# A change to a kernel

A Trainium2 kernel in Tile. Each change is traced through the code before it is run; then its result is given, and at the end why.

## The inputs

From the reference program:

~~~python
D_MODEL = 1024
BATCH = 1
SEQ = 1024
DEPTH = 1
N_HEADS = 8
N_KV_HEADS = 2
HEAD_DIM = 64
ATTN_WIDTH = N_HEADS * HEAD_DIM
KV_WIDTH = N_KV_HEADS * HEAD_DIM
WINDOW = 128
ATTN_BLOCK = 128
CONV_CH = 512
CONV_WIDTH = 31
Q_END = ATTN_WIDTH
K_END = Q_END + KV_WIDTH
V_END = K_END + KV_WIDTH
CONV_END = V_END + 2 * CONV_CH
IN_WIDTH = CONV_END + 2 * D_MODEL
N_EXPERTS = 32
TOP_K = 4
D_EXPERT = D_MODEL
SWIGLU_ALPHA = 1.702
SWIGLU_LIMIT = 7.0
MOE_BLOCK = 128
LN_EPS = 1e-5
DEEPNORM_ALPHA = (2 * DEPTH) ** 0.25
DEEPNORM_BETA = (8 * DEPTH) ** -0.25
kernel_name = "hybrid_swa_sink_conformer_moe_deepnorm"
_drawn_inputs = setup_inputs
def setup_inputs(seed: int = 0) -> dict:
    key = jax.random.key(seed)
    ks = jax.random.split(key, 24)
    def nrm(k, shape, scale):
        return jax.random.normal(k, shape, jnp.float32) * scale
    x = nrm(ks[0], (BATCH, SEQ, D_MODEL), 1.0)
    col_scale = jnp.ones((IN_WIDTH,), jnp.float32).at[K_END:V_END].set(DEEPNORM_BETA)
    w_in = nrm(ks[1], (DEPTH, D_MODEL, IN_WIDTH), D_MODEL ** -0.5) * col_scale
    b_in = nrm(ks[2], (DEPTH, IN_WIDTH), 0.02)
    attn_sinks = nrm(ks[3], (DEPTH, N_HEADS), 0.5)
    w_attn_br = nrm(ks[4], (DEPTH, ATTN_WIDTH, D_MODEL), ATTN_WIDTH ** -0.5 * DEEPNORM_BETA)
    conv_w = nrm(ks[5], (DEPTH, CONV_WIDTH, CONV_CH), CONV_WIDTH ** -0.5)
    conv_b = nrm(ks[6], (DEPTH, CONV_CH), 0.02)
    conv_ln_g = 1.0 + nrm(ks[7], (DEPTH, CONV_CH), 0.02)
    conv_ln_b = nrm(ks[8], (DEPTH, CONV_CH), 0.02)
    w_conv_br = nrm(ks[9], (DEPTH, CONV_CH, D_MODEL), CONV_CH ** -0.5 * DEEPNORM_BETA)
    b_conv_br = nrm(ks[10], (DEPTH, D_MODEL), 0.02)
    w_o = nrm(ks[11], (DEPTH, D_MODEL, D_MODEL), D_MODEL ** -0.5 * DEEPNORM_BETA)
    ln1_g = 1.0 + nrm(ks[12], (DEPTH, D_MODEL), 0.02)
    ln1_b = nrm(ks[13], (DEPTH, D_MODEL), 0.02)
    w_router = nrm(ks[14], (DEPTH, D_MODEL, N_EXPERTS), D_MODEL ** -0.5)
    b_router = nrm(ks[15], (DEPTH, N_EXPERTS), 0.01)
    w_up = nrm(ks[16], (DEPTH, N_EXPERTS, D_MODEL, 2 * D_EXPERT), D_MODEL ** -0.5)
    b_up = nrm(ks[17], (DEPTH, N_EXPERTS, 2 * D_EXPERT), 0.02)
    w_down = nrm(ks[18], (DEPTH, N_EXPERTS, D_EXPERT, D_MODEL), D_EXPERT ** -0.5 * DEEPNORM_BETA)
    b_down = nrm(ks[19], (DEPTH, N_EXPERTS, D_MODEL), 0.02)
    ln2_g = 1.0 + nrm(ks[20], (DEPTH, D_MODEL), 0.02)
    ln2_b = nrm(ks[21], (DEPTH, D_MODEL), 0.02)
    return {"x": x, "w_in": w_in, "b_in": b_in, "attn_sinks": attn_sinks, "w_attn_br": w_attn_br,
            "conv_w": conv_w, "conv_b": conv_b, "conv_ln_g": conv_ln_g, "conv_ln_b": conv_ln_b,
            "w_conv_br": w_conv_br, "b_conv_br": b_conv_br, "w_o": w_o, "ln1_g": ln1_g, "ln1_b": ln1_b,
            "w_router": w_router, "b_router": b_router, "w_up": w_up, "b_up": b_up,
            "w_down": w_down, "b_down": b_down, "ln2_g": ln2_g, "ln2_b": ln2_b}
def setup_inputs(seed=0):
    import zlib
    import numpy as np
    out = dict(_drawn_inputs(seed))
    spreads = {}
    factors = {'b_in': 5.049,
     'attn_sinks': 8.0,
     'conv_b': 5.464,
     'conv_ln_g': 7.29,
     'conv_ln_b': 8.0,
     'b_conv_br': 3.73,
     'b_router': 4.316,
     'b_up': 8.0,
     'b_down': 6.532,
     'ln2_g': 2.951,
     'ln2_b': 2.749}
    for name, (base, spread) in spreads.items():
        noise = np.random.default_rng([zlib.crc32(name.encode()), seed]).standard_normal(out[name].shape)
        drawn = base * np.exp(spread * noise) if base else spread * noise
        out[name] = jnp.asarray(drawn.astype(out[name].dtype))
    for name, factor in factors.items():
        out[name] = (out[name] * factor).astype(out[name].dtype)
    return out
~~~

## The kernel

This version passes the check below. Parts that the changes do not touch are left out, as marked.

~~~python
import math
from contextlib import ExitStack
import concourse.bass as bass
import concourse.tile as tile
from concourse import mybir
from concourse.masks import make_identity
from concourse._compat import with_exitstack
F32 = mybir.dt.float32
F32R = mybir.dt.float32r
BF16 = mybir.dt.bfloat16
I32 = mybir.dt.int32
U32 = mybir.dt.uint32
AF = mybir.ActivationFunctionType
ALU = mybir.AluOpType
AX = mybir.AxisListType
PSUM = bass.MemoryType.PSUM
DRAM = bass.MemoryType.DRAM
P = 128
S = 1024
D = 1024
NB = 8
KC = 8
NE = 32
TOPK = 4
CW = 31
PAD = CW - 1
Q_END, K_END, V_END, C_END = 512, 640, 768, 1792
ALPHA = 2.0 ** 0.25
EPS = 1e-5
NEG = -1e30
LIM = 7.0
SWA = 1.702
SIGC = float(1.0 / (1.0 + math.exp(-SWA * LIM)))
NPX = 64
NRAW = 6
NSPL = 5
CAPS = [320, 288, 256, 256, 256, 256, 192, 192, 192, 160, 160, 160, 160, 128, 128, 128,
        128, 128, 128, 128, 128, 128, 96, 96, 96, 64, 64, 64, 64, 64, 64, 64]
ORDER = [v for i in range(16) for v in (i, 31 - i)]
@with_exitstack
def kernel_body(ctx: ExitStack, tc: tile.TileContext, x, w_in, b_in, attn_sinks, w_attn_br,
                              conv_w, conv_b, conv_ln_g, conv_ln_b, w_conv_br, b_conv_br, w_o, ln1_g,
                              ln1_b, w_router, b_router, w_up, b_up, w_down, b_down, ln2_g, ln2_b, out,
                              dbg=None):
    nc = tc.nc
    x, w_in, b_in = x[0], w_in[0], b_in
    w_attn_br, w_conv_br, w_o = w_attn_br[0], w_conv_br[0], w_o[0]
    conv_w, w_router = conv_w[0], w_router[0]
    w_up, b_up, w_down, b_down = w_up[0], b_up[0], w_down[0], b_down[0]
    out = out[0]
    const = ctx.enter_context(tc.tile_pool(name="const", bufs=1))
    dram = ctx.enter_context(tc.tile_pool(name="dram", bufs=1, space=DRAM))
    ident = const.tile([P, P], F32, name="ident")
    make_identity(nc, ident)
    eps_t = const.tile([P, 1], F32, name="eps_t")
    nc.vector.memset(eps_t, EPS)
    hd = dram.tile([S, D], F32, name="hd")
    yd = dram.tile([S + P, D], F32, name="yd")
    xti = dram.tile([P, 2], I32, name="xti")
    xtf = dram.tile([P, 1], F32, name="xtf")
    def split(hi, lo, src):
        nc.scalar.activation(hi, src, AF.Copy)
        nc.vector.tensor_tensor(lo, src, hi.bitcast(F32), op=ALU.subtract)
    def mm3(o, ah, al, bh, bl, start, stop):
        nc.tensor.matmul(o, ah, bh, start=start, stop=False)
        nc.tensor.matmul(o, ah, bl, start=False, stop=False)
        nc.tensor.matmul(o, al, bh, start=False, stop=stop)
    with ExitStack() as dctx:
        dn = dctx.enter_context(tc.tile_pool(name="dn", bufs=1))
        wctx = ExitStack()
        wp = wctx.enter_context(tc.tile_pool(name="wp", bufs=2))
        ps = dctx.enter_context(tc.tile_pool(name="ps", bufs=1, space=PSUM))
        def slot(tag, name, dt=F32, shape=(P, S)):
            return dn.tile(list(shape), dt, name=name, tag=tag)
        def mmps(name):
            return ps.tile([P, 512], F32, name=name, tag="mm", bufs=3)
        xin = []
        for b in range(NB):
            t = slot(f"O{b}", f"xin{b}")
            nc.sync.dma_start(t, x[b * P:(b + 1) * P, :])
            xin.append(t)
            if b == 3:
# ... lines 83 to 89 left out
                srow = const.tile([1, 8], F32, name="srow")
                nc.scalar.dma_start(srow, attn_sinks)
        pcol = const.tile([P, 50], F32, name="pcol")
# ... lines 93 to 96 left out
        cw = const.tile([P, 4, CW], F32, name="cw")
# ... lines 98 to 101 left out
        sinks = const.tile([P, 8], F32, name="sinks")
        nc.gpsimd.partition_broadcast(sinks, srow)
        XH = [slot(f"X{k}", f"xh{k}", F32R) for k in range(KC)]
        XL = [slot(f"X{8 + k}", f"xl{k}", F32R) for k in range(KC)]
# ... lines 106 to 111 left out
        def tmp(name, shape=(P, S)):
            return wp.tile(list(shape), F32, name=name, tag="tmp", bufs=4)
        def load_w(name, *cols):
            raw = wp.tile([P, KC, P], F32, name="wraw" + name, tag="wraw")
            n = P // len(cols)
            for i, c0 in enumerate(cols):
                nc.sync.dma_start(raw[:, :, i * n:(i + 1) * n], w_in[:, c0:c0 + n].rearrange("(k p) n -> p k n", p=P))
            return split_w(raw, name)
        def split_w(raw, name):
            wh = wp.tile([P, KC, P], F32R, name="wh" + name, tag="wh")
            wl = wp.tile([P, KC, P], F32R, name="wl" + name, tag="wl")
            split(wh, wl, raw)
            return wh, wl
        def proj(name, *cols):
            wh, wl = load_w(name, *cols)
            o = []
            for h in range(2):
                t = mmps(f"{name}_{h}")
                for k in range(KC):
                    sl = slice(h * 512, (h + 1) * 512)
                    mm3(t, wh[:, k, :], wl[:, k, :], XH[k][:, sl], XL[k][:, sl], k == 0, k == KC - 1)
                o.append(t)
            return o
        A = []
        for c in range(4):
            a = slot(f"A{c}", f"a{c}", shape=(P, PAD + S))
            nc.gpsimd.memset(a[:, :PAD], 0.0)
            A.append(a)
        for c in range(4):
            sg = tmp(f"sg{c}")
            o = proj(f"ug{c}", V_END + 512 + c * P)
            for h in range(2):
# ... lines 144 to 148 left out
        Q = [slot(f"Q{c}", f"q{c}") for c in range(4)]
        KZ = [slot(f"Q{4 + g}", f"kz{g}") for g in range(2)]
        V = tmp("v")
        VT = slot("Q6", "vt", shape=(P, NB, P))
        nc.gpsimd.memset(KZ[0][64:128, :], 0.0)
        nc.gpsimd.memset(KZ[1][0:64, :], 0.0)
        bq = const.tile([P, 4], F32, name="bq")
# ... lines 156 to 158 left out
        swap = const.tile([P, P], F32, name="swapm")
# ... lines 160 to 176 left out
        for h in range(2):
            t = mmps(f"vT{h}")
            for i in range(4):
                nc.tensor.transpose(t[:, i * P:(i + 1) * P], V[:, (4 * h + i) * P:(4 * h + i + 1) * P], ident)
            nc.scalar.activation(VT[:, 4 * h:4 * h + 4, :], t.rearrange("p (b d) -> p b d", b=4), AF.Copy)
        mask = const.tile([P, 2 * P], F32, name="mask")
        nc.gpsimd.memset(mask, 0.0)
# ... lines 184 to 187 left out
        PT = slot("Q7", "pT", shape=(P, 2, 512))
        OH = [slot(f"O{c}", f"oh{c}", F32R) for c in range(4)]
        OL = [slot(f"O{4 + c}", f"ol{c}", F32R) for c in range(4)]
        for b in range(NB):
            nk = 1 if b == 0 else 2
            W = nk * P
# ... lines 194 to 196 left out
            for c in range(4):
                t = ps.tile([P, 2, 256], F32, name=f"s{b}{c}", tag="s", bufs=2)
# ... lines 199 to 202 left out
            mx = wp.tile([P, 8], F32, name=f"mx{b}", tag="mx")
            nm = wp.tile([P, 8], F32, name=f"nm{b}", tag="nm")
            es = wp.tile([P, 8], F32, name=f"es{b}", tag="es")
            dsum = wp.tile([P, 8], F32, name=f"dsum{b}", tag="dsum")
# ... lines 207 to 222 left out
            ot = ps.tile([P, 512], F32, name=f"o{b}", tag="o", bufs=1)
            for kc in range(nk):
                for g in range(2):
                    pt = ps.tile([P, 512], F32, name=f"pt{b}{kc}{g}", tag="pt", bufs=2)
# ... lines 227 to 235 left out
        C = [slot(f"C{c}", f"c{c}") for c in range(4)]
# ... lines 237 to 240 left out
        onesm = const.tile([P, P], F32, name="onesm")
        nc.vector.memset(onesm, 1.0 / 512.0)
        ZH = [slot(f"A{c}", f"zh{c}", F32R) for c in range(4)]
        ZL = []
# ... lines 245 to 271 left out
        M = [slot(f"Q{c}", f"m{c}") for c in range(KC)]
        for br in range(2):
            YH, YL = (OH, OL) if br == 0 else (ZH, ZL)
            for c in range(KC):
                cs = slice(c * P, (c + 1) * P)
                gt = tmp(f"gt{br}{c}")
                o = proj(f"gt{br}{c}", C_END + br * D + c * P)
                for h in range(2):
                    nc.scalar.activation(gt[:, h * 512:(h + 1) * 512], o[h], AF.Sigmoid, bias=bin_c(14 + br * 8 + c))
                raw = wp.tile([P, 4, P], F32, name=f"rbr{br}{c}", tag="wraw")
                if br == 0:
                    for g in range(2):
                        nc.sync.dma_start(raw[g * 64:(g + 1) * 64],
                                          w_attn_br[g * 256:(g + 1) * 256, cs].rearrange("(c p) n -> p c n", p=64))
                else:
                    nc.sync.dma_start(raw, w_conv_br[:, cs].rearrange("(c p) n -> p c n", p=P))
                wh = wp.tile([P, 4, P], F32R, name=f"whb{br}{c}", tag="wh")
                wl = wp.tile([P, 4, P], F32R, name=f"wlb{br}{c}", tag="wl")
                split(wh, wl, raw)
                for h in range(2):
                    sl = slice(h * 512, (h + 1) * 512)
# ... lines 293 to 302 left out
        wp = dctx.enter_context(tc.tile_pool(name="wp2", bufs=2, reuse_waits="tile"))
        rt = ctx.enter_context(tc.tile_pool(name="rt", bufs=1, side="right", reuse_waits="tile"))
        prt = rt.tile([P, 1], F32, name="prt")
        nc.gpsimd.iota(prt, pattern=[[0, 1]], base=0, channel_multiplier=1, allow_small_or_imprecise_dtypes=True)
        iota1 = rt.tile([P, 320], F32, name="iota1")
        nc.gpsimd.iota(iota1, pattern=[[1, 320]], base=1, channel_multiplier=0, allow_small_or_imprecise_dtypes=True)
        iota0 = rt.tile([P, NE], F32, name="iota0")
        nc.gpsimd.iota(iota0, pattern=[[1, NE]], base=0, channel_multiplier=0, allow_small_or_imprecise_dtypes=True)
        rev = rt.tile([64, NE], F32, name="rev")
        nc.gpsimd.iota(rev, pattern=[[-1, NE]], base=NE - 1, channel_multiplier=0, allow_small_or_imprecise_dtypes=True)
        ecol = rt.tile([64, 1], F32, name="ecol")
        nc.gpsimd.iota(ecol, pattern=[[0, 1]], base=0, channel_multiplier=1, allow_small_or_imprecise_dtypes=True)
        nc.gpsimd.tensor_scalar(ecol[32:64], ecol[32:64], -32.0, None, op0=ALU.add)
        trash = rt.tile([P, 2], F32, name="trash")
        nc.gpsimd.tensor_scalar(trash[:, 0:1], prt, float(S), None, op0=ALU.add)
        nc.gpsimd.tensor_scalar(trash[:, 1:2], prt, -1.0, -float(S), op0=ALU.mult, op1=ALU.add)
        g32 = rt.tile([P, 1], F32, name="g32")
        g64 = rt.tile([P, 1], F32, name="g64")
# ... lines 321 to 323 left out
        before = rt.tile([P, P], BF16, name="before")
        nc.gpsimd.memset(before, 1.0)
        nc.gpsimd.affine_select(before, before, pattern=[[1, P]], compare_op=ALU.is_gt, fill=0.0, base=0,
                                channel_multiplier=-1)
        onesb = rt.tile([P, P], BF16, name="onesb")
        nc.gpsimd.memset(onesb, 1.0)
        AUX = rt.tile([P, NB, NE, 8], BF16, name="AUX")
        nc.gpsimd.tensor_copy(AUX[:, :, :, 0], prt[:, :, None].to_broadcast([P, NB, NE]))
        for b in range(NB):
            nc.gpsimd.memset(AUX[:, b, :, 1], float(b * P))
        nc.gpsimd.memset(AUX[:, :, :, 2], 1.0)
        RMP = rt.tile([P, NB, NE], F32, name="RMP")
        ids = rt.tile([1, NE], I32, name="ids")
        nxi = rt.tile([1, 1], I32, name="nxi")
        capr = rt.tile([P, NE], F32, name="capr")
# ... lines 339 to 341 left out
        LG = []
        for i, ap in enumerate((ln1_g, ln1_b)):
            row = slot(f"C{i}", f"lrow{i}", shape=(1, D))
            nc.sync.dma_start(row, ap)
            bc = slot(f"A{i}", f"lbc{i}")
            nc.gpsimd.partition_broadcast(bc, row)
            LG.append(bc)
        WH, WL = [], []
        for k in range(KC):
            raw = wp.tile([P, D], F32, name=f"wo{k}", tag="wraw")
            nc.sync.dma_start(raw, w_o[k * P:(k + 1) * P, :])
            wh, wl = slot(f"X{k}", f"woh{k}", F32R), slot(f"X{8 + k}", f"wol{k}", F32R)
            split(wh, wl, raw)
            WH.append(wh)
            WL.append(wl)
# ... lines 357 to 359 left out
        brow = wp.tile([1, NE], F32, name="brow0", tag="brow0", bufs=1)
# ... lines 361 to 365 left out
        MSK = slot("A3", "MSK", BF16, (P, NB, NE))
        CM = wp.tile([P, NB + 1, NE], BF16, name="CM", tag="CM", bufs=1)
        RGT = slot("C3", "RGT", shape=(64, NB, P))
        for b in range(NB):
            hb = slot(f"O{b % 2}", f"hb{b}")
            nc.sync.dma_start(hb, x[b * P:(b + 1) * P, :])
            mh = wp.tile([P, KC, P], F32R, name=f"mh{b}", tag="wh")
            ml = wp.tile([P, KC, P], F32R, name=f"ml{b}", tag="wl")
            for k in range(KC):
                split(mh[:, k, :], ml[:, k, :], M[k][:, b * P:(b + 1) * P])
            st = wp.tile([P, 2, 6], F32, name=f"st{b}", tag="st")
            for h in range(2):
# ... lines 378 to 381 left out
                nc.vector.scalar_tensor_tensor(hb[:, sl], hb[:, sl], ALPHA, t, op0=ALU.mult, op1=ALU.add)
                nc.vector.bn_stats(st[:, h, :], hb[:, sl])
            mv = wp.tile([P, 2], F32, name=f"mv{b}", tag="mv")
            nc.vector.bn_aggr(mv, st)
            rstd = wp.tile([P, 1], F32, name=f"rstd{b}", tag="rstd")
            nc.scalar.activation(rstd, mv[:, 1:2], AF.Sqrt, bias=eps_t)
            nc.vector.reciprocal(rstd, rstd)
            nc.vector.scalar_tensor_tensor(hb, hb, mv[:, 0:1], LG[0], op0=ALU.subtract, op1=ALU.mult)
# ... lines 390 to 394 left out
            for i in range(2):
                t = ps.tile([P, 512], F32, name=f"hTp{b}{i}", tag="s", bufs=2)
# ... lines 397 to 399 left out
            t = ps.tile([P, 512], F32, name=f"lgp{b}", tag="o", bufs=1)
            for k in range(KC):
                nc.tensor.matmul(t[:, :P], hT[:, k, :], wr[:, k, :], start=k == 0, stop=k == KC - 1)
            sm = lambda n, sh, dt=F32: wp.tile([P, *sh], dt, name=f"{n}{b}", tag=n)
# ... lines 404 to 426 left out
            t = ps.tile([P, 512], F32, name=f"rkp{b}", tag="o", bufs=1)
# ... lines 428 to 431 left out
            t = ps.tile([P, 512], F32, name=f"rgp{b}", tag="o", bufs=1)
# ... lines 433 to 435 left out
            for h in range(2):
                sl = slice(h * 512, (h + 1) * 512)
                t = ps.tile([P, 512], F32, name=f"ybd{b}{h}", tag="pt", bufs=2)
# ... lines 439 to 441 left out
        small = lambda n, sh, dt=F32: wp.tile(list(sh), dt, name=n, tag=n, bufs=1)
        cm2 = small("cm2", [P, 2, NE], BF16)
        nc.vector.tensor_copy(cm2, CM[:, NB, None, :].to_broadcast([P, 2, NE]))
        t = ps.tile([P, 512], F32, name="cnt_ps", tag="o", bufs=1)
# ... lines 446 to 452 left out
        nc.vector.scalar_tensor_tensor(kcol, ccol, float(NE), rcol, op0=ALU.mult, op1=ALU.add)
# ... lines 454 to 461 left out
        t = ps.tile([P, 512], F32, name="ids_ps", tag="o", bufs=1)
        nc.tensor.matmul(t[0:1, 0:NE], ecol[0:NE], o2[0:NE, 0:NE], start=True, stop=True)
        nc.vector.tensor_copy(ids, t[0:1, 0:NE])
        gp = small("gp", [P, NB, NE])
        for i in range(2):
            t = ps.tile([P, 4, 64], F32, name=f"perm{i}", tag="pt", bufs=2)
# ... lines 468 to 471 left out
        for i in range(3):
            nc.vector.tensor_copy(AUX[:, :, :, 3 + i], gp)
            if i < 2:
                nc.vector.tensor_tensor(gp, gp, AUX[:, :, :, 3 + i], op=ALU.subtract)
        t = ps.tile([P, 512], F32, name="scnt_ps", tag="o", bufs=1)
        bcol = small("bcol", [NE, 2, P])
# ... lines 478 to 483 left out
        nc.vector.tensor_copy(idr, t[:, NE:2 * NE])
        nx, cum, cum2 = small("nx", [P, NE]), small("cum", [P, NE]), small("cum2", [P, NE])
        nc.vector.tensor_scalar(nx, over, 0.0, None, op0=ALU.is_gt)
        for m in range(1, S // P):
            nc.vector.scalar_tensor_tensor(nx, over, float(m * P), nx, op0=ALU.is_gt, op1=ALU.add)
        nc.vector.tensor_copy(cum, nx)
        for d in (1, 2, 4, 8, 16):
            nc.vector.tensor_copy(cum2[:, :d], cum[:, :d])
# ... lines 492 to 496 left out
        nc.vector.tensor_reduce(xcol[:, 1:2], cum2, axis=AX.X, op=ALU.add)
        nc.vector.tensor_tensor(cum, cum, nx, op=ALU.subtract)
        nc.vector.scalar_tensor_tensor(cum, cum, -float(P), capr, op0=ALU.mult, op1=ALU.add)
        nc.vector.tensor_scalar(nx, iota0, xcol[:, 1:2], None, op0=ALU.is_equal)
        nc.vector.tensor_tensor(idr, idr, nx, op=ALU.mult)
        nc.vector.tensor_reduce(xcol[:, 0:1], idr, axis=AX.X, op=ALU.add)
        nc.vector.tensor_tensor(cum, cum, nx, op=ALU.mult)
        nc.vector.tensor_reduce(xcol[:, 2:3], cum, axis=AX.X, op=ALU.add)
        nc.vector.tensor_scalar(xcol[:, 1:2], xcol[:, 1:2], float(NE - 1), None, op0=ALU.min)
        nc.vector.scalar_tensor_tensor(xcol[:, 2:3], prt, float(P), xcol[:, 2:3], op0=ALU.mult, op1=ALU.add)
        xci = small("xci", [P, 2], I32)
        nc.vector.tensor_copy(xci, xcol[:, 0:2])
        nc.sync.dma_start(xti[:, :], xci)
        nc.sync.dma_start(xtf[:, :], xcol[:, 2:3])
    mo = ctx.enter_context(tc.tile_pool(name="mo", bufs=2))
    ps = ctx.enter_context(tc.tile_pool(name="mps", bufs=2, space=PSUM))
    def acc(name):
        return ps.tile([P, 512], F32, name=name, tag="acc", bufs=6)
    def trp(name):
        return ps.tile([P, 512], F32, name=name, tag="tr", bufs=2)
    def mt_(name, shape, dt=F32, bufs=2, tag=None):
        return mo.tile(list(shape), dt, name=name, tag=tag or name.split(":")[0], bufs=bufs)
    class Expert:
        def __init__(self, pfx, cap, rm_of, aux_of, ev, fast=True):
            self.pfx, self.cap, self.rm_of, self.aux_of, self.ev = pfx, cap, rm_of, aux_of, ev
            full, rest = divmod(cap, P)
            self.blocks = [(P, i * P) for i in range(full)]
            c = full * P
            for w in (64, 32):
                if rest & w:
                    self.blocks.append((w, c))
                    c += w
            self.nb = len(self.blocks)
            self.fast = fast
            self.split = fast and full > 0
            self.raw, self.hi, self.lo, self.bias = {}, {}, {}, {}
            self.xg, self.x = {}, {}
            self.act = {}
            self.aT = {}
            self.ys = {}
        def t(self, tag, name, shape, dt=F32, bufs=2):
            return mo.tile(list(shape), dt, name=f"{self.pfx}{name}", tag=tag, bufs=bufs)
        def onehot(self):
            self.oh = oh = self.t("oh", "oh", [P, NB, 3 * P], BF16, 1)
            nfull = self.cap // P * P
            for b in range(NB):
                if nfull:
                    nc.vector.tensor_scalar(oh[:, b, :nfull], iota1[:, :nfull], self.rm_of(b), None, op0=ALU.is_equal)
                for i, (w, c) in enumerate(self.blocks):
                    if w < P:
                        nc.vector.tensor_scalar(oh[:, b, i * P:(i + 1) * P].rearrange("p (r w) -> p r w", w=w),
                                                iota1[:, None, c:c + w].to_broadcast([P, P // w, w]), self.rm_of(b),
                                                None, op0=ALU.is_equal)
        def indices(self):
            nb = self.nb
            t = trp(self.pfx + "auxp")
            for i in range(nb):
                for b in range(NB):
                    nc.tensor.matmul(t[:, i * 8:i * 8 + 6], self.oh[:, b, i * P:(i + 1) * P], self.aux_of(b),
                                     start=b == 0, stop=b == NB - 1)
            m = self.t("mt", "mt", [P, 4, 8], bufs=3)
            nc.vector.tensor_copy(m[:, :nb, 0:6], t[:, :nb * 8].rearrange("p (n c) -> p n c", c=8)[:, :, 0:6])
            self.gate = self.t("gate", "gate", [P, 4], bufs=3)
            tf, sf = self.t("tf", "tf", [P, 4]), self.t("sf", "sf", [P, 4])
            self.gi, self.si = self.t("gi", "gi", [P, 4], I32, 3), self.t("si", "si", [P, 4], I32, 3)
            nc.vector.tensor_tensor(tf[:, :nb], m[:, :nb, 0], m[:, :nb, 1], op=ALU.add)
            nc.vector.tensor_copy(self.gi[:, :nb], tf[:, :nb])
            nc.vector.tensor_reduce(self.gate[:, :nb], m[:, :nb, 3:6], axis=AX.X, op=ALU.add)
            nc.vector.tensor_scalar(sf[:, :nb], m[:, :nb, 2], trash[:, 1:2], trash[:, 0:1], op0=ALU.mult, op1=ALU.add)
            nc.vector.tensor_tensor(sf[:, :nb], sf[:, :nb], tf[:, :nb], op=ALU.add)
            for i, (w, c) in enumerate(self.blocks):
                if w == P:
                    nc.vector.tensor_copy(self.si[:, i:i + 1], sf[:, i:i + 1])
                else:
                    nc.vector.tensor_scalar(self.si[:, i:i + 1], sf[:, i:i + 1], float(P // w),
                                            (g32 if w == 32 else g64), op0=ALU.mult, op1=ALU.add)
        def gather(self, i):
            w = self.blocks[i][0]
            xg = self.xg[i] = self.t("xg", f"xg{i}", [P, D], bufs=2)
            nc.gpsimd.indirect_dma_start(out=xg[:w, :], out_offset=None, in_=hd[:, :],
                                         in_offset=bass.IndirectOffsetOnAxis(ap=self.gi[:w, i:i + 1], axis=0))
        def x_T(self, i):
            w = self.blocks[i][0]
            if w == P and self.fast:
                self.x[i] = (self.t("xh", f"xh{i}", [P, KC, P], F32R, 3), self.t("xl", f"xl{i}", [P, KC, P], F32R, 3))
            else:
                self.x[i] = (self.t("xh" if w == P else f"xr{w}", f"xr{i}", [P, KC, w], bufs=3 if w == P else 2),)
            n = 4 if w == P else 8
            for k0 in range(0, KC, n):
                t = trp(f"{self.pfx}xt{i}{k0}")
                for k in range(n):
                    nc.tensor.transpose(t[:, k * w:(k + 1) * w], self.xg[i][:w, (k0 + k) * P:(k0 + k + 1) * P],
                                        ident[:w, :w])
                tv = t[:, :n * w].rearrange("p (k t) -> p k t", k=n)
                if len(self.x[i]) == 2:
                    split(self.x[i][0][:, k0:k0 + n, :], self.x[i][1][:, k0:k0 + n, :], tv)
                else:
                    nc.scalar.activation(self.x[i][0][:, k0:k0 + n, :], tv, AF.Copy)
        def load(self, s):
            ev = self.ev()
            if s < 8:
                u, kh = divmod(s, 2)
                raw = self.t("raw", f"w{s}", [P, 4, 512], bufs=NRAW)
                nc.sync.dma_start(raw, w_up[bass.ds(ev, 1), kh * 512:(kh + 1) * 512, u * 512:(u + 1) * 512]
                                  .rearrange("e (k p) n -> p (e k) n", p=P))
            else:
                pr, jp = divmod(s - 8, 2)
                raw = self.t("raw", f"w{s}", [P, 2, D], bufs=NRAW)
                nc.sync.dma_start(raw, w_down[bass.ds(ev, 1), pr * 512:(pr + 1) * 512, :]
                                  .rearrange("e (p j) n -> p (e j) n", j=4)[:, 2 * jp:2 * jp + 2, :])
            self.raw[s] = raw
        def split_w(self, s):
            if self.split:
                n = 2 if s < 8 else 1
                self.hi[s], self.lo[s] = [], []
                for h in range(2):
                    src = self.raw[s][:, h * n:(h + 1) * n, :]
                    shape = [P, n, 512 * (2 // n)]
                    hi = self.t("whi", f"h{s}{h}", shape, F32R, NSPL)
                    lo = self.t("wlo", f"l{s}{h}", shape, F32R, NSPL)
                    split(hi, lo, src)
                    self.hi[s] += [hi[:, i, :] for i in range(n)]
                    self.lo[s] += [lo[:, i, :] for i in range(n)]
        def load_bias(self, u):
            row = self.brow = self.t("brow", f"br{u}", [1, 512], bufs=2)
            nc.sync.dma_start(row, b_up[bass.ds(self.ev(), 1), u * 512:(u + 1) * 512])
        def bias_of(self, u):
            row = self.brow
            nc.gpsimd.tensor_scalar(row[:, 1::2], row[:, 1::2], 1.0, None, op0=ALU.add)
            bc = self.t("bc", f"bc{u}", [P, 512])
            nc.gpsimd.partition_broadcast(bc, row)
            for i, (w, c) in enumerate(self.blocks):
                if w == P:
                    self.bias[u, i] = bc
                else:
                    ng = P // w
                    bg = self.bias[u, i] = self.t(f"bg{w}", f"bg{u}{i}", [P, 4 * w])
                    bv = bc.rearrange("p (f g t) -> p f g t", g=ng, t=8 // ng)
                    for g in range(ng):
                        nc.gpsimd.tensor_copy(bg[g * w:(g + 1) * w, :].rearrange("p (f t) -> p f t", f=64),
                                              bv[g * w:(g + 1) * w, :, g, :])
        def mm(self, s):
            if s < 8:
                u, kh = divmod(s, 2)
                if kh == 0:
                    self.acc = [acc(f"{self.pfx}u{u}_{i}") for i in range(self.nb)]
            elif s == 8:
                self.dacc = [[acc(f"{self.pfx}d{i}{h}") for h in range(2 if w == P else 1)]
                             for i, (w, c) in enumerate(self.blocks)]
            raw, hi, lo = self.raw.pop(s), self.hi.pop(s, None), self.lo.pop(s, None)
            for kk in range(4 if s < 8 else 2):
                k = 4 * kh + kk if s < 8 else 2 * (s - 8) + kk
                st, sp = k == 0, k == KC - 1
                for i, (w, c) in enumerate(self.blocks):
                    lhs = self.x[i] if s < 8 else self.aT[i]
                    if w == P:
                        for h in range(1 if s < 8 else 2):
                            o = self.acc[i] if s < 8 else self.dacc[i][h]
                            sl = slice(h * 512, (h + 1) * 512)
                            if self.fast:
                                mm3(o, lhs[0][:, k, :], lhs[1][:, k, :], hi[kk][:, sl], lo[kk][:, sl], st, sp)
                            else:
                                nc.tensor.matmul(o, lhs[0][:, k, :], raw[:, kk, sl], start=st, stop=sp)
                    else:
                        ng = P // w
                        for g in range(ng):
                            if s < 8:
                                o = self.acc[i][g * w:(g + 1) * w, :4 * w]
                                rhs = raw[:, kk, :].rearrange("p (f g t) -> p f g t", g=ng, t=8 // ng)[:, :, g, :]
                            else:
                                n = D // ng
                                o = self.dacc[i][0][g * w:(g + 1) * w, :n]
                                rhs = raw[:, kk, g * n:(g + 1) * n]
                            nc.tensor.matmul(o, lhs[0][:, k, :], rhs, start=st, stop=sp)
        def swiglu(self, u, i):
            w = self.blocks[i][0]
# ... lines 673 to 679 left out
            ln = self.t("ln", f"ln{u}{i}", [P, n // 2])
            nc.vector.tensor_scalar(ln, tt[:, 1::2], 1.0 - LIM, 1.0 + LIM, op0=ALU.max, op1=ALU.min)
            nc.vector.scalar_tensor_tensor(ln, tt[:, 0::2], LIM, ln, op0=ALU.min, op1=ALU.mult)
            nc.vector.scalar_tensor_tensor(self.act[u // 2, i][:, u % 2, :], sg, SIGC, ln, op0=ALU.min, op1=ALU.mult)
        def act_T(self, pr, i):
            w = self.blocks[i][0]
            if pr == 0:
                if w == P and self.fast:
                    self.aT[i] = (self.t("ah", f"ah{i}", [P, KC, P], F32R), self.t("al", f"al{i}", [P, KC, P], F32R))
                else:
                    self.aT[i] = (self.t("ah" if w == P else f"ar{w}", f"ar{i}", [P, KC, w], bufs=2 if w == P else 1),)
            ng = P // w
            nj = 4 // ng
            av = self.act[pr, i].rearrange("p u (f j) -> p j (u f)", j=nj)
            t = trp(f"{self.pfx}aT{i}{pr}")
            for j in range(nj):
                nc.tensor.transpose(t[:, j * P:(j + 1) * P], av[:, j, :], ident)
            if len(self.aT[i]) == 2:
                split(self.aT[i][0][:, 4 * pr:4 * pr + 4, :], self.aT[i][1][:, 4 * pr:4 * pr + 4, :],
                      t.rearrange("p (j t) -> p j t", j=4))
            else:
                tv = t[:, :nj * P].rearrange("p (j g t) -> p g j t", j=nj, g=ng)
                dst = self.aT[i][0][:, 4 * pr:4 * pr + 4, :].rearrange("p (g j) t -> p g j t", g=ng)
                for g in range(ng):
                    nc.scalar.activation(dst[:, g], tv[:, g], AF.Copy)
        def scale_out(self, i):
            w = self.blocks[i][0]
            n = D * w // P
            ys = self.ys[i] = self.t(f"ys{w}", f"ys{i}", [P, n], bufs=2 if w == P else 1)
            for h, a in enumerate(self.dacc[i]):
                m = min(n, 512)
                nc.scalar.activation(ys[:, h * m:(h + 1) * m], a[:, :m], AF.Copy, scale=self.gate[:, i:i + 1])
        def scatter(self, i):
            w = self.blocks[i][0]
            nc.gpsimd.indirect_dma_start(out=yd.rearrange("t (c d) -> (t c) d", c=P // w),
                                         out_offset=bass.IndirectOffsetOnAxis(ap=self.si[:, i:i + 1], axis=0),
                                         in_=self.ys.pop(i), in_offset=None, compute_op=ALU.add)
    with tc.manual_schedule():
        zt = mo.tile([P, D], F32, name="zt", tag="ys128", bufs=2)
        nc.gpsimd.memset(zt, 0.0)
        nc.sync.dma_start(yd[S:S + P, :], zt)
        def expert_of(j):
            ev = []
            def value():
                if not ev:
                    ev.append(nc.sync.value_load(ids[0:1, j:j + 1], min_val=0, max_val=NE - 1))
                return ev[0]
            return Expert(f"p{j}", CAPS[j], lambda b: RMP[:, b, j:j + 1], lambda b: AUX[:, b, j, 0:6], value)
        ex = [expert_of(j) for j in ORDER]
        NS = 12
        total = NS * NE
        def load_step(g):
            n, s = divmod(g, NS)
            ex[n].load(s)
            if s < 8 and s % 2 == 0:
                pass
        for g in range(NRAW):
            load_step(g)
        ex[0].onehot()
        ex[0].indices()
        for i in range(ex[0].nb):
            ex[0].gather(i)
            ex[0].x_T(i)
        ex[0].load_bias(0)
        ex[0].bias_of(0)
        for g in range(2):
            ex[g // NS].split_w(g % NS)
        pending = []
        for g in range(total):
            n, s = divmod(g, NS)
            e, nx = ex[n], ex[n + 1] if n + 1 < NE else None
            if g + 2 < total:
                ex[(g + 2) // NS].split_w((g + 2) % NS)
            e.mm(s)
            if g + NRAW < total:
                load_step(g + NRAW)
            if s in (0, 2, 4):
                e.load_bias(s // 2 + 1)
                e.bias_of(s // 2 + 1)
            elif s == 10 and nx:
                nx.load_bias(0)
                nx.bias_of(0)
            if s < 8 and s % 2:
                for i in range(e.nb):
                    e.swiglu(s // 2, i)
            if 4 <= s < 4 + e.nb:
                e.act_T(0, s - 4)
            if s == 8:
                for i in range(min(2, e.nb)):
                    e.act_T(1, i)
            if s == 9 and e.nb > 2:
                e.act_T(1, 2)
            if nx:
                if s == 0:
                    nx.onehot()
                if s == 1:
                    nx.indices()
                    for i in range(min(2, nx.nb)):
                        nx.gather(i)
                if s == 7:
                    nx.x_T(0)
                    if nx.nb > 2:
                        nx.gather(2)
                if s == 9 and nx.nb > 1:
                    nx.x_T(1)
                if s == 10 and nx.nb > 2:
                    nx.x_T(2)
            if s == 11:
                for i in range(e.nb):
                    e.scale_out(i)
                    pending.append((e, i))
            if pending and s in (3, 5, 6):
                pe, i = pending.pop(0)
                pe.scatter(i)
        for pe, i in pending:
            pe.scatter(i)
    nxv = nc.values_load(nxi[0:1, 0:1], min_val=0, max_val=NPX)
    with tc.For_i(0, nxv, 1) as it:
        xe = mo.tile([1, 2], I32, name="xe", tag="xe")
        nc.sync.dma_start(xe, xti[bass.ds(it, 1), :])
        xb = mo.tile([P, 1], F32, name="xb", tag="xb")
        nc.sync.dma_start(xb, xtf[bass.ds(it, 1), :].to_broadcast([P, 1]))
        ev = nc.sync.value_load(xe[0:1, 0:1], min_val=0, max_val=NE - 1)
        pv = nc.vector.value_load(xe[0:1, 1:2], min_val=0, max_val=NE - 1)
        rmx = mo.tile([P, NB], F32, name="rmx", tag="rmx")
        nc.vector.tensor_copy(rmx[:, :, None], RMP[:, :, bass.ds(pv, 1)])
        auxx = mo.tile([P, NB, 8], BF16, name="auxx", tag="auxx")
        nc.vector.tensor_copy(auxx[:, :, None, 0:6], AUX[:, :, bass.ds(pv, 1), 0:6])
        nc.vector.tensor_scalar(rmx, rmx, xb, None, op0=ALU.subtract)
        e = Expert("x", P, lambda b: rmx[:, b:b + 1], lambda b: auxx[:, b, 0:6], lambda: ev, fast=False)
        e.onehot()
        e.indices()
        e.gather(0)
        e.x_T(0)
        for s in range(12):
            e.load(s)
            if s < 8 and s % 2 == 0:
                e.load_bias(s // 2)
                e.bias_of(s // 2)
            e.mm(s)
            if s < 8 and s % 2:
                e.swiglu(s // 2, 0)
            if s in (3, 7):
                e.act_T(s // 4, 0)
        e.scale_out(0)
        e.scatter(0)
    LG2 = []
    for i, ap in enumerate((ln2_g, ln2_b)):
        row = mo.tile([1, D], F32, name=f"l2row{i}", tag="xg", bufs=2)
        nc.sync.dma_start(row, ap)
        bc = mo.tile([P, D], F32, name=f"l2bc{i}", tag="xh", bufs=3)
        nc.gpsimd.partition_broadcast(bc, row)
        LG2.append(bc)
    for b in range(NB):
        y = mo.tile([P, D], F32, name=f"fy{b}", tag="raw", bufs=6)
        nc.sync.dma_start(y, yd[b * P:(b + 1) * P, :])
        st = mo.tile([P, 2, 6], F32, name=f"fst{b}", tag="fst")
        for h in range(2):
            nc.vector.bn_stats(st[:, h, :], y[:, h * 512:(h + 1) * 512])
        mv = mo.tile([P, 2], F32, name=f"fmv{b}", tag="fmv")
        nc.vector.bn_aggr(mv, st)
        rstd = mo.tile([P, 1], F32, name=f"frs{b}", tag="frs")
        nc.scalar.activation(rstd, mv[:, 1:2], AF.Sqrt, bias=eps_t)
        nc.vector.reciprocal(rstd, rstd)
        nc.vector.scalar_tensor_tensor(y, y, mv[:, 0:1], LG2[0], op0=ALU.subtract, op1=ALU.mult)
        nc.vector.scalar_tensor_tensor(y, y, rstd, LG2[1], op0=ALU.mult, op1=ALU.add)
        nc.sync.dma_start(out[b * P:(b + 1) * P, :], y)
_INS = ['x', 'w_in', 'b_in', 'attn_sinks', 'w_attn_br', 'conv_w', 'conv_b', 'conv_ln_g', 'conv_ln_b', 'w_conv_br',
        'b_conv_br', 'w_o', 'ln1_g', 'ln1_b', 'w_router', 'b_router', 'w_up', 'b_up', 'w_down', 'b_down', 'ln2_g',
        'ln2_b']
_OUTS = [((1, S, D), 'float32')]
def kernel(**inputs):
# ... lines 852 to 858 left out
    for name in _INS:
        a = _np.ascontiguousarray(inputs[name])
        arrays[f"in_{name}_dram"] = a
        args.append(nc.dram_tensor(f"in_{name}_dram", a.shape, _mybir.dt.from_np(a.dtype), kind="ExternalInput").ap())
    for i, (shape, dtype) in enumerate(_OUTS):
        dt = _mybir.dt.from_np(_np.dtype(dtype))
        args.append(nc.dram_tensor(f"out_{i}_dram", shape, dt, kind="ExternalOutput").ap())
# ... lines 866 to 870 left out
~~~

## The check

Each version is built for the chip and then run in the instruction-level simulator with its race detector on. The run must end, and the outputs must be finite and agree with the reference within bounds. A version can fail by a data race, a semaphore race, a deadlock, NaN or inf, wrong values, a read of memory that it has not written, or a refusal by the build. The simulator fills memory that was never written with NaN and refuses most reads of bytes that still belong to an earlier tile. Tile gives a tile its slot at its first write; tiles of one tag take their slots in the order in which the code first writes them, while other ready work may be reordered; a deadlock over slots is found when the kernel is built.

## Change 1, to the kernel above

~~~diff
--- before.py
+++ after.py
@@ -56,6 +56,7 @@
     nc.vector.memset(eps_t, EPS)
     hd = dram.tile([S, D], F32, name="hd")
     yd = dram.tile([S + P, D], F32, name="yd")
+    bud = dram.tile([NE, 2 * D], F32, name="bud")
     xti = dram.tile([P, 2], I32, name="xti")
     xtf = dram.tile([P, 1], F32, name="xtf")
     def split(hi, lo, src):
@@ -132,6 +133,11 @@
                     mm3(t, wh[:, k, :], wl[:, k, :], XH[k][:, sl], XL[k][:, sl], k == 0, k == KC - 1)
                 o.append(t)
             return o
+        for i in range(2):
+            bu = tmp(f"bu{i}", (NE, S))
+            nc.scalar.dma_start(bu, b_up[:, i * S:(i + 1) * S])
+            nc.gpsimd.tensor_scalar(bu[:, 1::2], bu[:, 1::2], 1.0, None, op0=ALU.add)
+            nc.scalar.dma_start(bud[:, i * S:(i + 1) * S], bu)
         A = []
         for c in range(4):
             a = slot(f"A{c}", f"a{c}", shape=(P, PAD + S))
@@ -327,7 +333,7 @@
                                 channel_multiplier=-1)
         onesb = rt.tile([P, P], BF16, name="onesb")
         nc.gpsimd.memset(onesb, 1.0)
-        AUX = rt.tile([P, NB, NE, 8], BF16, name="AUX")
+        AUX = rt.tile([P, NB, NE, 6], BF16, name="AUX")
         nc.gpsimd.tensor_copy(AUX[:, :, :, 0], prt[:, :, None].to_broadcast([P, NB, NE]))
         for b in range(NB):
             nc.gpsimd.memset(AUX[:, b, :, 1], float(b * P))
@@ -508,7 +514,8 @@
         nc.vector.tensor_copy(xci, xcol[:, 0:2])
         nc.sync.dma_start(xti[:, :], xci)
         nc.sync.dma_start(xtf[:, :], xcol[:, 2:3])
-    mo = ctx.enter_context(tc.tile_pool(name="mo", bufs=2))
+    mctx = ExitStack()
+    mo = mctx.enter_context(tc.tile_pool(name="mo", bufs=2))
     ps = ctx.enter_context(tc.tile_pool(name="mps", bufs=2, space=PSUM))
     def acc(name):
         return ps.tile([P, 512], F32, name=name, tag="acc", bufs=6)
@@ -556,9 +563,9 @@
                                      start=b == 0, stop=b == NB - 1)
             m = self.t("mt", "mt", [P, 4, 8], bufs=3)
             nc.vector.tensor_copy(m[:, :nb, 0:6], t[:, :nb * 8].rearrange("p (n c) -> p n c", c=8)[:, :, 0:6])
-            self.gate = self.t("gate", "gate", [P, 4], bufs=3)
+            self.gate = self.t("gate", "gate", [P, 4], bufs=4)
             tf, sf = self.t("tf", "tf", [P, 4]), self.t("sf", "sf", [P, 4])
-            self.gi, self.si = self.t("gi", "gi", [P, 4], I32, 3), self.t("si", "si", [P, 4], I32, 3)
+            self.gi, self.si = self.t("gi", "gi", [P, 4], I32, 4), self.t("si", "si", [P, 4], I32, 5)
             nc.vector.tensor_tensor(tf[:, :nb], m[:, :nb, 0], m[:, :nb, 1], op=ALU.add)
             nc.vector.tensor_copy(self.gi[:, :nb], tf[:, :nb])
             nc.vector.tensor_reduce(self.gate[:, :nb], m[:, :nb, 3:6], axis=AX.X, op=ALU.add)
@@ -572,7 +579,7 @@
                                             (g32 if w == 32 else g64), op0=ALU.mult, op1=ALU.add)
         def gather(self, i):
             w = self.blocks[i][0]
-            xg = self.xg[i] = self.t("xg", f"xg{i}", [P, D], bufs=2)
+            xg = self.xg[i] = self.t("xg", f"xg{i}", [P, D], bufs=3)
             nc.gpsimd.indirect_dma_start(out=xg[:w, :], out_offset=None, in_=hd[:, :],
                                          in_offset=bass.IndirectOffsetOnAxis(ap=self.gi[:w, i:i + 1], axis=0))
         def x_T(self, i):
@@ -619,11 +626,10 @@
                     self.lo[s] += [lo[:, i, :] for i in range(n)]
         def load_bias(self, u):
             row = self.brow = self.t("brow", f"br{u}", [1, 512], bufs=2)
-            nc.sync.dma_start(row, b_up[bass.ds(self.ev(), 1), u * 512:(u + 1) * 512])
+            nc.sync.dma_start(row, bud[bass.ds(self.ev(), 1), u * 512:(u + 1) * 512])
         def bias_of(self, u):
             row = self.brow
-            nc.gpsimd.tensor_scalar(row[:, 1::2], row[:, 1::2], 1.0, None, op0=ALU.add)
-            bc = self.t("bc", f"bc{u}", [P, 512])
+            bc = self.t("bc", f"bc{u}", [P, 512], bufs=3)
             nc.gpsimd.partition_broadcast(bc, row)
             for i, (w, c) in enumerate(self.blocks):
                 if w == P:
@@ -633,8 +639,8 @@
                     bg = self.bias[u, i] = self.t(f"bg{w}", f"bg{u}{i}", [P, 4 * w])
                     bv = bc.rearrange("p (f g t) -> p f g t", g=ng, t=8 // ng)
                     for g in range(ng):
-                        nc.gpsimd.tensor_copy(bg[g * w:(g + 1) * w, :].rearrange("p (f t) -> p f t", f=64),
-                                              bv[g * w:(g + 1) * w, :, g, :])
+                        nc.scalar.activation(bg[g * w:(g + 1) * w, :].rearrange("p (f t) -> p f t", f=64),
+                                             bv[g * w:(g + 1) * w, :, g, :], AF.Copy)
         def mm(self, s):
             if s < 8:
                 u, kh = divmod(s, 2)
@@ -735,8 +741,9 @@
                 pass
         for g in range(NRAW):
             load_step(g)
-        ex[0].onehot()
-        ex[0].indices()
+        for e in ex[:2]:
+            e.onehot()
+            e.indices()
         for i in range(ex[0].nb):
             ex[0].gather(i)
             ex[0].x_T(i)
@@ -771,24 +778,20 @@
                 e.act_T(1, 2)
             if nx:
                 if s == 0:
-                    nx.onehot()
-                if s == 1:
-                    nx.indices()
-                    for i in range(min(2, nx.nb)):
+                    for i in range(nx.nb):
                         nx.gather(i)
-                if s == 7:
-                    nx.x_T(0)
-                    if nx.nb > 2:
-                        nx.gather(2)
-                if s == 9 and nx.nb > 1:
-                    nx.x_T(1)
-                if s == 10 and nx.nb > 2:
-                    nx.x_T(2)
+                if 8 <= s < 8 + nx.nb:
+                    nx.x_T(s - 8)
+                if n + 2 < NE:
+                    if s == 4:
+                        ex[n + 2].onehot()
+                    if s == 6:
+                        ex[n + 2].indices()
             if s == 11:
                 for i in range(e.nb):
                     e.scale_out(i)
                     pending.append((e, i))
-            if pending and s in (3, 5, 6):
+            if pending and s in (2, 7):
                 pe, i = pending.pop(0)
                 pe.scatter(i)
         for pe, i in pending:
@@ -803,7 +806,7 @@
         pv = nc.vector.value_load(xe[0:1, 1:2], min_val=0, max_val=NE - 1)
         rmx = mo.tile([P, NB], F32, name="rmx", tag="rmx")
         nc.vector.tensor_copy(rmx[:, :, None], RMP[:, :, bass.ds(pv, 1)])
-        auxx = mo.tile([P, NB, 8], BF16, name="auxx", tag="auxx")
+        auxx = mo.tile([P, NB, 6], BF16, name="auxx", tag="auxx")
         nc.vector.tensor_copy(auxx[:, :, None, 0:6], AUX[:, :, bass.ds(pv, 1), 0:6])
         nc.vector.tensor_scalar(rmx, rmx, xb, None, op0=ALU.subtract)
         e = Expert("x", P, lambda b: rmx[:, b:b + 1], lambda b: auxx[:, b, 0:6], lambda: ev, fast=False)
@@ -823,22 +826,24 @@
                 e.act_T(s // 4, 0)
         e.scale_out(0)
         e.scatter(0)
+    mctx.close()
+    fin = ctx.enter_context(tc.tile_pool(name="fin", bufs=2, reuse_waits="tile"))
     LG2 = []
     for i, ap in enumerate((ln2_g, ln2_b)):
-        row = mo.tile([1, D], F32, name=f"l2row{i}", tag="xg", bufs=2)
+        row = fin.tile([1, D], F32, name=f"l2row{i}", tag=f"l2row{i}", bufs=1)
         nc.sync.dma_start(row, ap)
-        bc = mo.tile([P, D], F32, name=f"l2bc{i}", tag="xh", bufs=3)
+        bc = fin.tile([P, D], F32, name=f"l2bc{i}", tag=f"l2bc{i}", bufs=1)
         nc.gpsimd.partition_broadcast(bc, row)
         LG2.append(bc)
     for b in range(NB):
-        y = mo.tile([P, D], F32, name=f"fy{b}", tag="raw", bufs=6)
+        y = fin.tile([P, D], F32, name=f"fy{b}", tag="fy", bufs=8)
         nc.sync.dma_start(y, yd[b * P:(b + 1) * P, :])
-        st = mo.tile([P, 2, 6], F32, name=f"fst{b}", tag="fst")
+        st = fin.tile([P, 2, 6], F32, name=f"fst{b}", tag="fst")
         for h in range(2):
             nc.vector.bn_stats(st[:, h, :], y[:, h * 512:(h + 1) * 512])
-        mv = mo.tile([P, 2], F32, name=f"fmv{b}", tag="fmv")
+        mv = fin.tile([P, 2], F32, name=f"fmv{b}", tag="fmv")
         nc.vector.bn_aggr(mv, st)
-        rstd = mo.tile([P, 1], F32, name=f"frs{b}", tag="frs")
+        rstd = fin.tile([P, 1], F32, name=f"frs{b}", tag="frs")
         nc.scalar.activation(rstd, mv[:, 1:2], AF.Sqrt, bias=eps_t)
         nc.vector.reciprocal(rstd, rstd)
         nc.vector.scalar_tensor_tensor(y, y, mv[:, 0:1], LG2[0], op0=ALU.subtract, op1=ALU.mult)
~~~

### Trace

1. The diff, hunk by hunk.
   - `bud`, a DRAM tile [32, 2048] F32, is added.
   - A loop of two trips loads `b_up` halves into `tmp` tiles (tag "tmp", bufs 4), adds 1 to odd columns on GpSimd, and stores to `bud`.
   - `AUX` shrinks its last dim from 8 to 6.
   - `mo` moves into its own `mctx`.
   - `gate` goes to 4 bufs, `gi` to 4, `si` to 5, `xg` to 3, `bc` to 3.
   - `load_bias` reads `bud`; the +1 leaves `bias_of`; the `bg` copies move from GpSimd to ScalarE.
   - Prologue: one-hot and indices for experts 0 and 1. Main loop: gathers at s=0, `x_T` at s=8.., one-hot of n+2 at s=4, indices at s=6, scatters at s=2 and 7.
   - `auxx` becomes 6 wide.
   - `mctx.close()`, then pool `fin` with `reuse_waits="tile"`.

2. `bud` production. `bu = tmp(f"bu{i}", (NE, S))` is [32, 1024], loaded from `b_up[:, i*S:(i+1)*S]`; `b_up = b_up[0]` is [32, 2048], so both halves fit. `bu[:, 1::2]` covers 512 odd columns; the half starts at 0 or 1024, both even, so parity matches the old `row[:, 1::2]` on 512-column slices starting at 0, 512, 1024, 1536. Both trips together fill all 2048 columns of 32 rows. `load_bias` reads row ev, columns u*512 to (u+1)*512, within bounds. The add is fp32 in both versions, so the values are the same.

3. Is `bud` written before it is read? The reads carry a run-time row `bass.ds(self.ev(), 1)`. `bud` is a Tile-tracked DRAM tile, as `hd` and `xti` are, and `xti[bass.ds(it, 1), :]` is an existing read of this form. The store precedes in program order, so Tile draws the RAW edge and waits on the DMA semaphore. The Trainium skill's DMA page says a dependent DMA needs the first one's completion semaphore; that wait is the edge.

4. Slots of "tmp". `tmp` is called twice before `sg0`; bufs is 4, and each `bu` is released by its store. `sg0`, `sg1` take the other two; `sg2` waits for the store of `bu0`, which depends on no later work. No cycle. `wp`'s slot size is set by the max shape, so there is no growth.

5. `AUX` width. Writers: indices 0, 1, 2 and `3 + i` for i to 2, so 0..5: all six are written. Readers: `AUX[:, :, :, 3 + i]` in the `gp` subtraction, `AUX[:, b, j, 0:6]`, `AUX[:, :, bass.ds(pv, 1), 0:6]`. The copy into `auxx[:, :, None, 0:6]` fills the tile. Row stride is now 12 bytes, a multiple of the 2-byte element: aligned. The left-out lines could hold an index 6 or 7; the printed readers need none.

6. PSUM "tr" column use in `indices` stays at stride 8, width 6, unchanged.

7. Experts' order and slot lifetimes of `oh` (1 buf). Prologue: `ex[0].onehot()`, `ex[0].indices()`, then `ex[1].onehot()` reuses the slot after the matmuls of `ex[0].indices()`. In the loop n, s=4 writes `ex[n+2].oh`; `ex[n+1].oh` was consumed at s=6 of n-1. One at a time: fine. `manual_schedule` keeps the written order, and each waited release precedes its waiter in that order.

8. `gi` with 4 bufs. Writes at n, s=6 are expert n+2's. Live then: expert n+1's, whose gathers were at n, s=0. One is enough. `tf`, `sf`, `mt` are local to `indices`.

9. `gate` with 4 bufs. It is written at n, s=6 for n+2 and last read by `scale_out` at s=11 of its own expert. At the write, gates n, n+1, n+2 are live: three. The tile reused by n+2 is that of n-2, last read at n-2, s=11. Closed.

10. `si` with 5 bufs: do pending scatters outlive the slot? Each expert adds nb entries at s=11; two are popped per expert, at s=2 and s=7. CAPS give nb: 320 → 2 full plus 64 = 3; 288 → 2+32 = 3; 256 → 2; 192 → 128+64 = 2; 160 → 2; 128 → 1; 96 → 64+32 = 2; 64 → 1. ORDER is 0, 31, 1, 30, 2, 29, ... so nb runs 3, 1, 3, 1, 2, 1, 2, 1, ....
    After n=0: pending 3. During n=1: pops two, left 1 (e0 i2); adds 1 → 2 (e0 i2, e1). n=2: pops both, adds 3 → 3. n=3: pops two, left e2 i2, adds e3 → 2. n=4: pops both. So e0's last scatter is at n=2, s=2. `si` of expert 5 reuses e0's slot, written at n=3, s=6. Written after the last read: no cycle. Later pairs have 2 then 1, less backlog; the order's end pairs 15 (128) with 16 (128), nb 1 each. 96-cap experts are indices 22-24, at i = 9, 8, 7, paired with caps 160, 192, 192: 2 then 2, two pops each. Backlog stays at two.

11. `ys` slots: `ys128` 2 bufs, `ys64` 1, `ys32` 1. `zt` takes one ys128 slot and frees after its DMA. At n=0, s=11 `scale_out` of e0 writes two ys128 and one ys64. At n=1, s=11, e1 (cap 64) writes `ys64`, first needing e0's ys64 slot. Is e0 i2's scatter issued by then? Pops in n=1: s=2 gives e0 i0; s=7 gives e0 i1. e0 i2 (w=64, tag ys64) is still pending and is popped only at n=2, s=2. So `e1.scale_out(0)` at n=1, s=11 asks for the single `ys64` slot while its holder is released by a scatter written later in the program.

12. Does that block for ever? Under `manual_schedule`, the write of e1's `ys64` on ScalarE must wait for the scatter on GpSimd that comes at n=2, s=2. These are different engines, so the question is whether the wait is an in-order cycle. The old code popped at s = 3, 5, 6: three pops, so e0 was emptied before s=11 of n=1. Now the scatter of e0 i2 is traced after e1's `scale_out`. The scatter's operands are e0's `ys` and `si`, both ready, so data alone makes no cycle. But between them on GpSimd and ScalarE: the GpSimd queue before the scatter at n=2, s=2 holds the gathers at n=2, s=0 and `partition_broadcast` for n=2, s=0 and s=2. The s=0 gathers of e3 need `xg` slots, freed by PE transposes of e2 at n=1, s=8 to 10. The ones at n=1, s=10 for e2 i2 come before s=11. The bias broadcasts of e2 at n=2 need `bc` slots. With 3 `bc` bufs, the readers of the `bc` come on ScalarE (`bg` copies) and in `swiglu`.

13. Following that `bc` chain. e1 has w=64, so each `bc` of e1 is read by ScalarE `bg` copies issued before s=11: freed. e2's u=0 `bc` is loaded at n=1, s=10, u=1 at n=2, s=0, u=2 at s=2. Slots three back are e1's u=1, 2, 3, whose `bg` copies precede. But e2's own u=0 `bg64` copies also precede s=11 on ScalarE. So a run-time GpSimd queue might reach the scatter while ScalarE waits. Yet slot allocation itself is made in the given order: the tile's slot is taken at its first write, and when that instruction is next the only holder's release depends on a scatter that is not yet scheduled. With order held by `manual_schedule`, the wait points forward. Per-engine order alone would let GpSimd go ahead. Whether the scheduler holds each engine's order or the whole order is not printed, so this must be settled against ScalarE's other work.

14. Testing the per-engine reading: GpSimd must reach the e0 i2 scatter without ScalarE passing e1's `scale_out`. Ahead of it: gathers of e3 at n=2, s=0 (one, w=64). `gi` of e3 is written at n=1, s=6 on VectorE: done. `xg` slots: e2's three gathers fill three slots at n=1, s=0; e3's takes the slot of e2 i0, freed by the transposes at n=1, s=8: done. Broadcast rows come on SyncE, whose loads at n=2 need `raw` slots freed by PE matmuls; `brow` for e2 u=2 at n=2, s=2 follows raw loads of steps g+6 at n=2, s=0 and s=1 plus s=2. The load at g needs the `raw` slot of step g, so it waits for `e2.mm(0..2)`. Those need `dacc`/`acc` PSUM: acc has 6 bufs. e1's `dacc` is one bank, read by e1's `scale_out`; e2's u0 takes three, u1 three more at mm(2). At mm(0), the six banks: e1 u1, u2, u3, d (one each), then e2's three. At mm(2) three more: the total since e1's d is 6 new banks, and e1's d bank is freed only by `e1.scale_out`, which waits for the scatter. The broadcast at s=2 waits on the `brow` behind the load freed by mm(2), and `pending` is popped after `bias_of`. With the split of step 2, which mm(2) needs, that closes a cycle even per engine. Also e2's `mm(0)` needs `hi`/`lo` splits on ScalarE, and those of steps 2 and up are queued behind `scale_out`.

15. Remaining places. The ScalarE `bg` copy starts at partitions 0, 32, 64 or 96, in and out alike: legal. `x_T` at s=8 to 10 uses `xh` 3 bufs while e's `x` is free after s=7. Three gathers fit three `xg`. `fin` after `mctx.close()` reuses space with tile waits; its total, about 8*4 KiB plus four 4 KiB rows, is small.

16. Weighing: data, values and bounds close. The single `ys64` slot, held by e0 i2 until a scatter written after `e1.scale_out(0)`, is met on every schedule that keeps the written order. The forecast is a deadlock over slots when the kernel is built.

Verdict before the run: it deadlocks (chance of passing: 5 in 100).

### Result

The version deadlocked.

~~~text
DeadlockException: Deadlock detected!
Tile p31ys0_6161 (needed by I-6162, InstActivation from kernel.py::717) is waiting for a slot of tag 'ys64' of pool 'mo' (bufs=1); all of that tag's slots are held by p0ys2_5858.
Tile p1w8_6357 (needed by I-6358, InstDMACopy from kernel.py::612) is waiting for a slot of tag 'raw' of pool 'mo' (bufs=6); all of that tag's slots are held by p1w2_6068, p1w3_6095, p1w4_6125, p1w5_6159, p1w6_6214, p1w7_6277.
If the tiles on a line above must be live at the same time, raise bufs= for their tag or give some of them another tag.
  line 871, in kernel: with _tile.TileContext(nc) as tc:
~~~

## Trying a fix

Step 11 found it: `p31ys0`, written at n=1, s=11, needs the only `ys64` slot, held by `p0ys2`, whose scatter `s in (2, 7)` leaves for n=2. The `raw` line follows. Repair: a third scatter in time; it takes no space.

~~~diff
--- before.py
+++ after.py
@@ -792,5 +792,5 @@
                     e.scale_out(i)
                     pending.append((e, i))
-            if pending and s in (2, 7):
+            if pending and (s in (2, 7) or s == 5 and len(pending) > 1):
                 pe, i = pending.pop(0)
                 pe.scatter(i)
~~~

Three pending scatters now leave at s=2, 5 and 7; two leave at 2 and 7, one at 2. No expert has over three blocks, so `pending` empties before each s=11. An expert writes at most two `ys128`, one `ys64` and one `ys32`, within their bufs. No tile is added. The early close of `mctx` remains as a risk the deadlock could have hidden. Chance of passing: 85 in 100.

The patched version passed the check.

The run confirms the schedule: the build ends and the simulated run passes, though not on a chip. That clears `AUX`, the pools and `mctx` together, not singly. The patch cures the fault. It gives up the two-scatter limit at s=2 and 7 for three-block p0 and p1 only, adding s=5. The single `ys64` and `ys32` still rely on the holder's scatter being free of the next write of its tag. Emptying `pending` before s=11 is enough for that. An expert with four blocks would leave one scatter over, a risk wherever the next expert writes a tile of the same tag.

## Why change 1 failed

The deciding rule, given with the check, is that tiles of one tag are first written in the order of the code, so a one-slot tag needs its holder's last reader to be free of the next writer. Here that reader sits behind work that the next `scale_out` holds up. Before the change, pops at `s in (3, 5, 6)` emptied three entries before s=11.

On a chip. The build stops while the instructions are being ordered, so no program exists and nothing reaches a chip.

The trace in hindsight. The forecast was right. Steps 11 and 14 decided it, one with the slot and the other with the cycle. Two steps contain slips. Step 13: "e2's own u=0 `bg64` copies" is false: e2 is p1, cap 288, whose small block is 32, so the tag is `bg32`. Its sentence "Per-engine order alone would let GpSimd go ahead" is false too: step 14's chain holds GpSimd short of the scatter under per-engine order as well. Step 14: "the six banks: e1 u1, u2, u3, d (one each), then e2's three" counts seven; the six are u2, u3, d and three of e2. Its later count of six new banks after d is right. Step 13 left open whether order is held per engine or as a whole; the message's raw wait, with w0 and w1 no longer among the holders, shows p1 work going on past the blocked write. The message lists no `acc` wait; step 14's split link suffices. The patched version leaves every buffer count alone, and its pass bears out the order of the scatters as the fault.

To carry over. When a change moves a tile's last reader or the write that reuses its slot, list both for each tag, with its `bufs`. Here these are the holder's scatter and the next `scale_out` that needs its slot. The last reader must be written first, or nothing that it waits for, on any queue up to it, may depend on that write.
